# A change to a kernel

A Trainium2 kernel in raw Bass. Each change is traced through the code before it is run; then its result is given, and at the end why.

## The inputs

From the reference program:

~~~python
D_MODEL = 1024
BATCH = 1
SEQ = 1024
DEPTH = 1
DEC_BATCH = 8
DEC_SEQ = 1
PAST_LEN = 4096
PAGE_SIZE = 128
MEM_LEN = 256
CONV_CH = 512
CONV_WIDTH = 31
SWA_HEADS = 8
SWA_KV_HEADS = 2
SWA_GROUP = SWA_HEADS // SWA_KV_HEADS
SWA_HEAD_DIM = 64
WINDOW = 128
BLOCK = WINDOW
SWA_SCALE = SWA_HEAD_DIM ** -0.5
MEM_HEADS = 4
MEM_HEAD_DIM = 128
MEM_SCALE = MEM_HEAD_DIM ** -0.5
REL_BUCKETS = 32
REL_MAX_DIST = 128
PEER_HEADS = 8
PEER_N_KEYS = 128
PEER_N_EXPERTS = PEER_N_KEYS * PEER_N_KEYS
PEER_DK = 128
PEER_DK_HALF = PEER_DK // 2
PEER_TOPK = 16
PEER_BLOCK = 128
N_BRANCH = 3
EPS = 1e-6
NEG_INF = -1e30
W_GLU = 2 * CONV_CH
W_Q = SWA_HEADS * SWA_HEAD_DIM
W_KV = SWA_KV_HEADS * SWA_HEAD_DIM
W_QM = MEM_HEADS * MEM_HEAD_DIM
W_GATE = N_BRANCH * D_MODEL
IN_COLS = W_GLU + W_Q + 2 * W_KV + W_QM + W_GATE
IN_SPLITS = (W_GLU, W_GLU + W_Q, W_GLU + W_Q + W_KV, W_GLU + W_Q + 2 * W_KV, W_GLU + W_Q + 2 * W_KV + W_QM)
~~~

The reference program's inputs, by name, type and shape:

~~~text
x_prompt: float32 [1, 1024, 1024]
x_sample: float32 [8, 1, 1024]
cache_conv: float32 [1, 8, 30, 512]
cache_swa_k: float32 [1, 8, 128, 2, 64]
cache_swa_v: float32 [1, 8, 128, 2, 64]
cache_mem_k: float32 [1, 8, 256, 4, 128]
cache_mem_v: float32 [1, 8, 256, 4, 128]
mem_prompt: float32 [1, 256, 1024]
rel_bias_table: float32 [32, 8]
norm1_g: float32 [1, 1024]
w_in: float32 [1, 1024, 5376]
conv_dw_w: float32 [1, 31, 512]
conv_dw_b: float32 [1, 512]
conv_ln_g: float32 [1, 512]
conv_ln_b: float32 [1, 512]
w_conv_out: float32 [1, 512, 1024]
swa_sinks: float32 [1, 8]
w_swa_out: float32 [1, 512, 1024]
mem_norm_g: float32 [1, 1024]
w_mem_kv: float32 [1, 1024, 1024]
w_mem_out: float32 [1, 512, 1024]
w_out: float32 [1, 1024, 1024]
norm2_g: float32 [1, 1024]
peer_w_q: float32 [1, 1024, 1024]
peer_keys: float32 [1, 8, 2, 128, 64]
peer_w_down: float32 [1, 16384, 1024]
peer_w_up: float32 [1, 16384, 1024]
final_norm_g: float32 [1024]
~~~

## The kernel

This version passes the check below. Parts that the changes do not touch are left out, as marked.

~~~python
from contextlib import ExitStack
import concourse.bass as bass
from concourse import mybir
import math
import numpy as np
ALU = mybir.AluOpType
ACT = mybir.ActivationFunctionType
AX = mybir.AxisListType
F32 = mybir.dt.float32
U32 = mybir.dt.uint32
P = 128
D = 1024
# ... lines 13 to 15 left out
KD = D // P
NT = SEQ // P
GC = T // 3
MEM = 256
CH = 512
# ... lines 21 to 30 left out
HEADS = 8
TOPK = 16
SLOTS = HEADS * TOPK
# ... lines 34 to 38 left out
DRING = 8
URING = 4
SEL_OPS = HEADS * 24 + 4
def build_kernel(nc, x_prompt, x_sample, xT, memT, w_chunks, w_gates, w_o, w_q, keysT, bias_tab, onehot, sinks_bc,
                 sinks_s, g1, gm, g2, gf, conv_w, conv_b, ln_g, ln_b, cacheT, cache_conv, cache_k, cache_v,
                 cache_kT, memkT, cache_mv, w_down, w_up,
# ... lines 45 to 47 left out
    scratch_x1 = nc.dram_tensor("scratch_x1", (T, D), F32, kind="Internal").ap()
    scratch_xb = nc.dram_tensor("scratch_xb", (NB, D), F32, kind="Internal").ap()
    scratch_sc = nc.dram_tensor("scratch_sc", (NB * HEADS, 2 * NKEYS), F32, kind="Internal").ap()
    scratch_ids = nc.dram_tensor("scratch_ids", (NB, SLOTS), U32, kind="Internal").ap()
    scratch_gate = nc.dram_tensor("scratch_gate", (NB, SLOTS), F32, kind="Internal").ap()
    with ExitStack() as ctx:
# ... lines 54 to 56 left out
        def sem(name):
            return ctx.enter_context(nc.semaphore(name))
        def at(offset, *shape):
            n = math.prod(shape)
            v = arena[:, offset:offset + n]
# ... lines 62 to 88 left out
        MG = 32768
        mergedT = at(MG, NT, KD, P)
        mergedS = at(MG + NT * KD * P, KD, NB)
        RG = MG + KD * T
# ... lines 93 to 95 left out
        def wait_loop(eng, sem, value):
            if isinstance(value, int) and value <= 0:
                return
            eng.wait_ge(sem, value)
            if not isinstance(value, int):
                eng.sem_inc(passed, 1)
# ... lines 102 to 126 left out
        with nc.Block() as block:
            @block.sync
            def _(sp):
# ... lines 130 to 145 left out
            def _(pool):
# ... lines 147 to 158 left out
            def _(act):
# ... lines 160 to 167 left out
                act.activation(std.rearrange("p (g n) -> p g n", g=3), groups(0), ACT.Sqrt, bias=eps,
                               scale=1.0 / D).then_inc(std_ready, 1)
                act.activation(stdm, psum[:, 3, 0:MEM], ACT.Sqrt, bias=eps, scale=1.0 / D).then_inc(std_ready, 1)
                for i, (kind, c) in enumerate(CHUNKS):
                    if kind == "a":
                        continue
                    act.wait_ge(chunk_done, i + 1)
                    src = groups(i % 2)
                    if kind == "b":
# ... lines 177 to 182 left out
                        continue
                    if kind == "k":
                        act.activation(kN[:, 0, :], psum[:, 6, 0:P], ACT.Copy)
                        act.activation(kN[0:NB, 1, :], psum[0:NB, 6, P:2 * P], ACT.Copy)
                        dst = kT[:, P:P + T].rearrange("p (g n) -> p g n", g=3)
                    elif kind == "v":
                        for b in range(2):
                            act.activation(vN[:, 1 + 4 * b:5 + 4 * b, :],
                                           psum[:, 3 * (i % 2) + b, :].rearrange("p (t n) -> p t n", n=P), ACT.Copy)
# ... lines 192 to 196 left out
                    act.activation(dst, src, ACT.Copy).then_inc(set_free[i % 2], 1)
            @block.tensor
            def _(pe):
# ... lines 200 to 210 left out
                for i, (kind, c) in enumerate(CHUNKS):
# ... lines 212 to 216 left out
                    for k in range(KD):
                        if i == 0:
                            pe.wait_ge(h_ready, k + 1)
                        first, last = k == 0, k == KD - 1
                        if kind in ("a", "b", "k", "q", "qm"):
                            for g in range(3):
                                mm = pe.matmul(psum[:, s + g, 0:GC], w[:, k, :], hT[:, k, g * GC:(g + 1) * GC],
                                               start=first, stop=last)
# ... lines 225 to 249 left out
            def _(dve):
# ... lines 251 to 257 left out
                for k in range(KD):
                    dve.scalar_tensor_tensor(out=hT[:, k, :], in0=hT[:, k, :], scalar=g1s[:, k:k + 1], in1=std,
                                             op0=ALU.mult, op1=ALU.mult).then_inc(h_ready, 1)
                link(dve.reciprocal(stdm, stdm))
                for k in range(KD):
                    dve.scalar_tensor_tensor(out=mT[:, k, :], in0=mT[:, k, :], scalar=gms[:, k:k + 1], in1=stdm,
                                             op0=ALU.mult, op1=ALU.mult).then_inc(h_ready, 1)
                for c in range(NC):
                    dve.wait_ge(chunk_done, 2 * c + 2)
                    dve.wait_ge(sig_ready, c + 1)
                    dve.tensor_tensor(uT[:, c, HALO:HALO + T].rearrange("p (g n) -> p g n", g=3), groups(1),
                                      sig[:, c % 2, :].rearrange("p (g n) -> p g n", g=3), ALU.mult)\
# ... lines 270 to 273 left out
                for c in range(NC):
                    acc = yT[:, c, 0:SEQ]
                    link(dve.tensor_scalar(acc, uT[:, c, 0:SEQ], cw[:, c, 0:1], cb[:, c:c + 1], ALU.mult, ALU.add))
                    for t in range(1, TAPS):
                        link(dve.scalar_tensor_tensor(out=acc, in0=uT[:, c, t:t + SEQ], scalar=cw[:, c, t:t + 1],
                                                      in1=acc, op0=ALU.mult, op1=ALU.add))
                    link(dve.tensor_copy(us[:, c, :, HALO], uT[:, c, HALO + SEQ:HALO + T]))
                    link(dve.tensor_tensor(prod, us[:, c], cw[:, c, :].unsqueeze(1).broadcast_to([P, NB, TAPS]),
                                           ALU.mult))
                    link(dve.tensor_reduce(yT[:, c, SEQ:T], prod, AX.X, ALU.add))
                    link(dve.tensor_scalar(yT[:, c, SEQ:T], yT[:, c, SEQ:T], cb[:, c:c + 1], None, ALU.add))
# ... lines 285 to 297 left out
        with nc.Block() as block:
            @block.tensor
            def _(pe):
# ... lines 301 to 317 left out
            def _(dve):
                for g in range(3):
                    dve.wait_ge(lsum, g + 1)
                    for c in range(NC):
                        y = yT[:, c, g * GC:(g + 1) * GC]
                        dve.scalar_tensor_tensor(out=y, in0=psum[:, g, 0:GC], scalar=-1.0 / CH, in1=y,
                                                 op0=ALU.mult, op1=ALU.add).then_inc(lcent, 1)
                dve.wait_ge(lcent, 3 * NC)
                for g in range(3):
# ... lines 327 to 329 left out
                    for c in range(NC):
                        y = yT[:, c, g * GC:(g + 1) * GC]
                        dve.tensor_tensor(y, y, lnstd[:, g, :], ALU.mult).then_inc(lnorm, 1)
            @block.scalar
            def _(act):
# ... lines 335 to 339 left out
                act.activation(lastu[0:HALO], psum[0:HALO, 6, :].rearrange("p (c n) -> p c n", c=NC), ACT.Copy)\
                   .then_inc(u_rows, 1)
                act.activation(lastsu[0:NB], psum[0:NB, 7, :].rearrange("p (c n) -> p c n", c=NC), ACT.Copy)\
# ... lines 343 to 354 left out
            def _(sp):
# ... lines 356 to 384 left out
        QM = 30400
# ... lines 386 to 442 left out
        with nc.Block() as block:
            @block.sync
            def _(sp):
# ... lines 446 to 455 left out
                skew = bass.AP(tensor=scratch_line.tensor, offset=0, ap=[[1, P], [LINE, HEADS], [1, 2 * P]])
                sp.dma_start(flipped, skew).then_inc(bias_here, 16)
                for c in range(4):
                    src = bass.AP(tensor=scratch_line.tensor, offset=((c // 2) * 4 + c % 2) * LINE + P - 1,
# ... lines 460 to 479 left out
            def _(pool):
# ... lines 481 to 490 left out
                for c in range(NC):
                    qm_d = bass.AP(tensor=arena.ap().tensor if callable(arena.ap) else arena, offset=QM + c * NB,
                                   ap=[[52100, P], [33, NB]])
                    pool.tensor_copy(qm_d, qT[:, c, SEQ:T]).then_inc(masked, 1)
                    qmm_d = bass.AP(tensor=arena.ap().tensor if callable(arena.ap) else arena,
                                    offset=QM + 256 + 33 * c * NB, ap=[[52100, P], [33, NB]])
# ... lines 497 to 500 left out
            def _(pe):
# ... lines 502 to 623 left out
            def _(dve):
# ... lines 625 to 631 left out
                for s in range(NU + 1):
                    if s >= 1:
                        m, g = (s - 1) // WG, (s - 1) % WG
                        dve.wait_ge(cgate, s)
                        dve.tensor_tensor(mergedT[:, 2 * g:2 * g + 2, m, :], csig.rearrange("p (t n) -> p t n", t=2),
                                          psum[:, 7, 2 * P:4 * P].rearrange("p (t n) -> p t n", t=2), ALU.mult)\
                           .then_inc(ctaken, 1)
                    if s < NU:
# ... lines 640 to 645 left out
                        if kind == "swa":
                            bb = (bias if n else bias0)[:, 4 * hf:4 * hf + 4, :]
                            link(dve.scalar_tensor_tensor(out=prob[:, b], in0=S, scalar=SCALE, in1=bb,
                                                          op0=ALU.mult, op1=ALU.add))
# ... lines 650 to 652 left out
                            dve.tensor_scalar(nm[:, b], mx[:, b], -1.0, None, ALU.mult).then_inc(pre_done, 1)
                        else:
                            link(dve.tensor_reduce(mx[:, b], S, AX.X, ALU.max))
                            dve.tensor_scalar(nm[:, b], mx[:, b], -MSCALE, None, ALU.mult).then_inc(pre_done, 1)
                    if s >= 1:
# ... lines 658 to 660 left out
                        if units[u][0] == "swa":
                            link(dve.tensor_tensor(rs[:, b], rs[:, b], es[:, b], ALU.add))
                        link(dve.reciprocal(rd[:, b], rs[:, b]))
                        dve.tensor_tensor(prob[:, b], prob[:, b],
                                          rd[:, b].unsqueeze(2).broadcast_to([P, 4, 2 * P]), ALU.mult)\
# ... lines 666 to 669 left out
                link(dve.scalar_tensor_tensor(out=sw, in0=psum[0:32, 0:2, 0:WIN + 1], scalar=SCALE,
                                              in1=bias_s[0:32], op0=ALU.mult, op1=ALU.add))
# ... lines 672 to 674 left out
                dve.tensor_scalar(nms[0:32], mxs[0:32], -1.0, None, ALU.mult).then_inc(smax, 1)
                dve.wait_ge(kr_used, NB)
                link(dve.tensor_reduce(mxm[0:32], psum[0:32, 2, 0:MEM], AX.X, ALU.max))
                dve.tensor_scalar(nmm[0:32], mxm[0:32], -MSCALE, None, ALU.mult).then_inc(smax, 1)
                dve.wait_ge(sexp, 2)
                link(dve.tensor_tensor(rss[0:32], rss[0:32], ess[0:32], ALU.add))
                link(dve.reciprocal(rds[0:32], rss[0:32]))
                dve.tensor_tensor(sw, sw, rds[0:32].unsqueeze(2).broadcast_to([32, 2, WIN + 1]), ALU.mult)\
                   .then_inc(snorm, 1)
                link(dve.reciprocal(rdm[0:32], rsm[0:32]))
                dve.tensor_scalar(psm[0:32], psm[0:32], rdm[0:32], None, ALU.mult).then_inc(snorm, 1)
            @block.scalar
            def _(act):
                act.wait_ge(line_mm, 1)
                act.activation(line[0:HEADS, 0:LINE - 1], psum[0:HEADS, 7, 0:LINE - 1], ACT.Copy)\
                   .then_inc(line_ready, 1)
                act.wait_ge(mk_turned, 1)
                for t in range(2):
                    act.activation(memKT[:, :, t * P:(t + 1) * P],
                                   psum[:, 4 + t, :].rearrange("p (h n) -> p h n", h=NC), ACT.Copy)\
# ... lines 695 to 697 left out
                act.activation(bias, turned_back, ACT.Copy).then_inc(bias_ready, 1)
                act.activation(bias0[:, :, P:2 * P], turned_back[:, :, P:2 * P], ACT.Copy).then_inc(bias_ready, 1)
                for s in range(NU + 2):
# ... lines 701 to 718 left out
                    if 1 <= s <= NU:
# ... lines 720 to 723 left out
                        act.activation(probT[:, u % 2],
                                       psum[:, 4:6, :].rearrange("p b (i n) -> p (b i) n", n=P), ACT.Copy)\
                           .then_inc(tev_done, 1)
                    if s >= 2:
# ... lines 728 to 736 left out
                        act.activation(dst, src, ACT.Copy).then_inc(o_done, 1)
# ... lines 738 to 747 left out
                act.activation(pst, psum[:, 4, 0:64].rearrange("p (j r) -> p j r", j=2), ACT.Copy).then_inc(scopy, 1)
                act.activation(pmt, psum[:, 4, 64:128].rearrange("p (j r) -> p j r", j=2), ACT.Copy)\
                   .then_inc(scopy, 1)
                act.activation(pslast[0:1], psum[0:1, 5, 0:64].rearrange("p (j r) -> p j r", j=2), ACT.Copy)\
# ... lines 752 to 754 left out
                act.activation(qT[:, :, SEQ:T], psum[:, 6, 0:32].rearrange("p (c b) -> p c b", b=NB), ACT.Copy)\
                   .then_inc(so, 1)
                act.wait_ge(vr_used, NB)
                act.activation(qmT[:, :, SEQ:T], psum[:, 7, 0:32].rearrange("p (c b) -> p c b", b=NB), ACT.Copy)\
# ... lines 759 to 775 left out
        def columns(v, first, tiles):
            return v[:, first:first + tiles * P].rearrange("p (t n) -> p t n", t=tiles) if tiles else \
                v[:, first:first + NB].rearrange("p (t n) -> p t n", t=1)
        with nc.Block() as block:
            @block.sync
            def _(sp):
# ... lines 782 to 787 left out
            def _(pe):
                for i, (m, br, g) in enumerate(pairs):
# ... lines 790 to 794 left out
                    first, n = groups3[g]
                    cols = slice(first, first + n)
# ... lines 797 to 804 left out
            def _(act):
                for i, (m, br, g) in enumerate(pairs):
# ... lines 807 to 813 left out
            def _(dve):
                n_add = 0
                for i, (m, br, g) in enumerate(pairs):
# ... lines 817 to 821 left out
                    if br:
                        dve.tensor_tensor(gprod[:, i % 2, 0:n], gsig[:, i % 2, 0:n], value[:, 0:n], ALU.mult)\
                           .then_inc(taken, 1)
                        dve.wait_ge(taken, i + 1)
                        for out, first, tiles in merged_parts(m, g):
                            dve.tensor_tensor(out, out, columns(gprod[:, i % 2, :], first, tiles), ALU.add)\
                               .then_inc(added, 1)
                            n_add += 1
                    else:
                        parts = merged_parts(m, g)
                        for out, first, tiles in parts:
                            dve.tensor_tensor(out, columns(gsig[:, i % 2, :], first, tiles),
                                              columns(value, first, tiles), ALU.mult)\
                               .then_inc(taken if out is parts[-1][0] else added, 1)
                        n_add += len(parts) - 1
        xb = at(0, NT, D)
        wq = at(8192, KD, D)
        keys = at(16384, HEADS, 2 * NKEYS)
        scur = at(18432, HEADS, 2, NKEYS)
        xcur = at(20480, D)
        x1cur = at(21504, D)
        gfb = at(22528, D)
        ybuf = at(23552, D)
# ... lines 845 to 861 left out
        idN = at(E1 + 1792, SLOTS).bitcast(U32)
        idD = at(E1 + 1920, SLOTS).bitcast(U32)
        idU = at(E1 + 2048, SLOTS).bitcast(U32)
        gateN = at(E1 + 2176, HEADS, TOPK)
        gateD = at(E1 + 2304, SLOTS)
        dots = at(E1 + 2432, SLOTS)
        coef = at(E1 + 2560, SLOTS)
        gel = at(E1 + 2688, SLOTS)
        diag = at(E1 + 2816, 4, P)
        xnext = at(E1 + 3328, D)
        assert E1 + 3328 + D <= MG
        wo = at(RG, KD, D)
        x1s = at(RG + 8192, D)
        xbs = at(RG + 9216, D)
        xin = at(21504, 2, D)
        g2b = at(23552, D)
        rowD = at(MG, DRING, D)
        rowU = at(MG + DRING * D, URING, D)
        R2 = NB * HEADS
        st2 = small[:, 320:352]
        st3 = small[:, 352:400]
        hsum, hrec = st3[:, 0:8], st3[:, 8:16]
# ... lines 884 to 890 stand in the diff
        x1_std = sem("x1_std")
        x1_rec = sem("x1_reciprocal")
        xb_done = sem("xb_done")
        wq_here = sem("peer_w_q_here")
        key_zero = sem("key_zero")
        xnext_ready = sem("next_x_copied")
        xT_done = sem("xb_turned")
# ... lines 898 to 901 left out
        sc_copied = sem("peer_scores_copied")
        smp_out = sem("sample_rows_out")
        sel = sem("select_step")
        sel_exp = sem("select_exp")
        xcur_here = sem("block_x_copied")
        ids_ready = sem("expert_lists_ready")
        gD = [sem(f"down_rows_here{i}") for i in range(DRING)]
        gU = [sem(f"up_rows_here{i}") for i in range(URING)]
        dot_done = sem("dots_done")
# ... lines 911 to 943 left out
        def copy_xT(act, r):
            act.activation(xbT[:, :, 0:r], psum[:, 4:6, :].rearrange("p b (k n) -> p (b k) n", n=P)[:, :, 0:r],
                           ACT.Copy).then_inc(xT_copied, 1)
        def copy_q(act, r):
            act.activation(pqT[:, :, 0:r], psum[:, 6:8, :].rearrange("p b (k n) -> p (b k) n", n=P)[:, :, 0:r],
                           ACT.Copy).then_inc(pq_copied, 1)
        def copy_scores(act, dst, r):
            act.activation(dst[0:r].rearrange("p (b h) n -> p b (h n)", b=4), psum[0:r, 4:8, :], ACT.Copy)\
               .then_inc(sc_copied, 1)
# ... lines 953 to 961 left out
        def select_head_ids(link, p, svh, sih, sfh, bh, cih, ijh, ijfh, pk, idh):
            dve = nc.vector
            cd, c2 = cand[0:p], cand2[0:p]
            link(dve.tensor_tensor(cd, svh[:, 0, :].unsqueeze(2).broadcast_to([p, TOPK, TOPK]),
                                   svh[:, 1, :].unsqueeze(1).broadcast_to([p, TOPK, TOPK]), ALU.add))
# ... lines 967 to 980 left out
            link(dve.tensor_tensor(o2, o1, sfh.unsqueeze(2).broadcast_to(full), ALU.mult))
            link(dve.tensor_reduce(pk, o2, AX.X, ALU.add))
            link(dve.scalar_tensor_tensor(out=idh, in0=pk[:, 0, :], scalar=float(NKEYS), in1=pk[:, 1, :],
                                          op0=ALU.mult, op1=ALU.add))
        def linker(dve, first):
            k = [0]
            def link(ins):
                k[0] += 1
                ins.then_inc(sel, 1)
                wait_loop(dve, sel, first + k[0])
            return link
        gate_full = [P, HEADS, TOPK]
        def block_keys(link, h):
            select_head_keys(link, P, scur[:, h], sv[:, h], si[:, h])
        def block_ids(link, h):
            select_head_ids(link, P, sv[:, h], si[:, h], sif[:, h], best[:, h], ci[:, h], ij[:, h], ijf[:, h],
                            pick[:, h], idN[:, h * TOPK:(h + 1) * TOPK])
        def gates_shift(link):
            link(nc.vector.tensor_tensor(gateN, best, best[:, :, 0:1].broadcast_to(gate_full), ALU.subtract))
        def gates_norm(link):
# ... lines 1001 to 1011 stand in the diff
                        sp.wait_ge(xb_done, n - 1)
                    if n < NT:
                        sp.dma_start(xin[:, n % 2, :], x_prompt[n * P:(n + 1) * P, :]).then_inc(x_here[n % 2], 16)
                    else:
                        sp.dma_start(x1s[0:NB, :], x_sample).then_inc(x_here[0], 16)
                    if n == 1:
                        sp.dma_start(wq, w_q).then_inc(wq_here, 16)
# ... lines 1019 to 1024 left out
                          .then_inc(x1_out[(n - 1) % 2], 16)
                sp.wait_ge(x1_done, NT + 1)
                sp.dma_start(scratch_x1[SEQ:T, :], x1s[0:NB, :]).then_inc(x1_out[0], 16)
                sp.wait_ge(xb_done, NT + 1)
                sp.dma_start(scratch_xb, xbs[0:NB, :]).then_inc(smp_out, 16)
                sp.wait_ge(smp_out, 16)
                sp.wait_ge(x1_out[0], 16 * 5)
                sp.wait_ge(x1_out[1], 16 * 4)
# ... lines 1033 to 1048 stand in the diff
                                           wo[:, k, h * 512:(h + 1) * 512], start=(k == 0), stop=(k == KD - 1))
                    mm.then_inc(o_mm, 1)
                    if n == 1:
                        pe.wait_ge(xb_done, 1)
                        turn_x(pe, xb[:, 0, :], P)
                        pe.wait_ge(wq_here, 48)
                        pe.wait_ge(xT_copied, 1)
                        for h in range(HEADS):
                            query_head(pe, h, P)
                        pe.wait_ge(pq_copied, 1)
                        score_keys(pe, P)
# ... lines 1060 to 1066 stand in the diff
                    dve.wait_ge(o_mm, n + 1)
                    dve.wait_ge(x_here[n % 2], 16 * (n // 2 + 1))
                    dve.tensor_tensor(x1.rearrange("p (h n) -> p h n", h=2), x1.rearrange("p (h n) -> p h n", h=2),
                                      psum[0:r, 2 * (n % 2):2 * (n % 2) + 2, :], ALU.add).then_inc(x1_done, 1)
                    dve.wait_ge(x1_std, n + 1)
                    dve.reciprocal(st2[0:r, n:n + 1], st2[0:r, n:n + 1]).then_inc(x1_rec, 1)
# ... lines 1073 to 1085 stand in the diff
            @block.scalar
            def _(act):
                act.wait_ge(initialised, 5)
                for n in range(NT + 1):
                    r = tile_rows(n)
                    x1 = xin[:, n % 2, :] if n < NT else x1s[0:NB, :]
                    dst = xb[:, n, :] if n < NT else xbs[0:NB, :]
                    s_ = st2[0:r, n:n + 1]
                    act.wait_ge(x1_done, n + 1)
                    act.activation(dst, x1, ACT.Square, accum_out=s_).then_inc(x1_sq, 1)
# ... lines 1096 to 1112 stand in the diff
        idcols = at(G0 + 288, NB).bitcast(U32)
        gatecols, dcols, ccols, gcols = (at(G0 + 296 + 8 * i, NB) for i in range(4))
        cmask = at(G0 + 328, NB, NB)
        ys = at(G0 + 1024, D)
        ysq = at(G0 + 2048, D)
        acc = at(G0 + 4096, D)
        x1keep = at(G0 + 3072, D)
        xbc = at(0, NB, D)
# ... lines 1121 to 1127 left out
        SAMPLE_DOWN = (NT * SLOTS // DRING + 1) * 16
# ... lines 1129 to 1135 left out
        sy = sem("sample_y")
        sysq = sem("sample_y_squared")
        systd = sem("sample_y_std")
        AT_SUM, AT_COEF2, AT_OUT = 1, 8, 12
        AT_KEYS = {16 + 10 * h: h for h in range(HEADS)}
        AT_IDS = {21 + 10 * h: h for h in range(HEADS)}
        AT_COEF1, AT_GATES, AT_GATES_NORM = 74, 98, 112
        AT_LISTS2, AT_LISTS1 = 24, 96
# ... lines 1144 to 1149 stand in the diff
                    eng.wait_ge(up_dve, j // URING)
                else:
                    eng.wait_ge(up_done, FIRST_LAST + (j // URING - 1) * (URING - 1) + j % URING + 1)
            else:
                wait_loop(eng, up_done, (it - 1) * SLOTS + j - URING + 1)
        KEYS_READ = 24 * (HEADS - 1) + 10
        with nc.Block() as block:
# ... lines 1157 to 1163 left out
            def kind(it):
                if not isinstance(it, int):
                    return True, True, True, None, True
                return it < NT, it >= 1, it + 1 < NT, it + 2 <= NT, it >= 2
            @block.gpsimd
            def _(pool):
                def step(it):
                    down, up, _, _, _ = kind(it)
                    last = isinstance(it, int) and it == NT
                    for j in range(SLOTS):
                        if j == AT_LISTS2 and up:
# ... lines 1175 to 1200 stand in the diff
                                .then_inc(gD[j % DRING], 16)
                        if last and j == 8:
                            pool.wait_ge(lists_in, 32)
                            for b in range(NB):
                                pool.indirect_dma_start(rowD[:, b, :], None, w_down,
                                                        bass.IndirectOffsetOnAxis(ap=idcols[:, b:b + 1], axis=0))\
                                    .then_inc(gD[b], 16)
                        if last and j == 36:
                            for b in range(NB):
                                pool.wait_ge(sdot, b + 1)
                                pool.indirect_dma_start(rowD[:, b, :], None, w_up,
# ... lines 1212 to 1218 stand in the diff
                def sum_up(it):
                    wait_loop(dve, up_done, (it - 1) * SLOTS if not isinstance(it, int) or it <= NT else NT * SLOTS - SLOTS // URING)
                    wait_loop(dve, x1_here, (it - 1) * 16)
                    wait_loop(dve, y_out, (it - 2) * 16)
                    dve.tensor_tensor(ybuf.rearrange("p (h n) -> p h n", h=2),
                                      x1cur.rearrange("p (h n) -> p h n", h=2), psum[:, 0:2, :], ALU.add)\
                       .then_inc(y_sum, 1)
                def norm_out(it):
# ... lines 1227 to 1229 left out
                    dve.scalar_tensor_tensor(out=ybuf, in0=ybuf, scalar=mrec, in1=gfb, op0=ALU.mult,
                                             op1=ALU.mult).then_inc(y_ready, 1)
                def second_half(it):
                    wait_loop(dve, gelu2, it)
                    dve.tensor_tensor(coef[:, HALF:], gel[:, HALF:], gateD[:, HALF:], ALU.mult).then_inc(coef2, 1)
                    wait_loop(dve, coef2, it)
                    if kind(it)[0]:
                        dve.tensor_copy(gateD, gateN.rearrange("p h k -> p (h k)")).then_inc(gates_moved, 1)
                def step(it):
# ... lines 1239 to 1244 stand in the diff
                        if j == AT_SUM and write:
                            sum_up(it)
                        if j == AT_COEF2 and up:
# ... lines 1248 to 1271 stand in the diff
                            dve.wait_ge(ss_here, 32)
                            select_head_keys(link2, R2, ssc[0:R2], sv[0:R2, 0], si[0:R2, 0])
                        if samples_chosen and j == 50:
                            select_head_ids(link2, R2, sv[0:R2, 0], si[0:R2, 0], sif[0:R2, 0], best[0:R2, 0],
                                            ci[0:R2, 0], ij[0:R2, 0], ijf[0:R2, 0], pick[0:R2, 0], ids_s[0:R2])
                            link2(dve.tensor_scalar(gg, best[0:R2, 0, :], best[0:R2, 0, 0:1], None, ALU.subtract))
                        if samples_chosen and j == 96:
                            dve.wait_ge(sx, 1)
# ... lines 1280 to 1285 stand in the diff
                        dve.tensor_tensor_reduce(rowD[:, j % DRING, :], rowD[:, j % DRING, :], xcur, 1.0, 0.0,
                                                 ALU.mult, ALU.add, dots[:, j:j + 1]).then_inc(dot_done, 1)
                k = [0]
                def link2(ins):
                    k[0] += 1
                    ins.then_inc(sel2, 1)
                    dve.wait_ge(sel2, k[0])
# ... lines 1293 to 1299 left out
                for j in range(URING - 1, SLOTS, URING):
                    q = j // URING
                    dve.wait_ge(gU[URING - 1], ((NT - 1) * (SLOTS // URING) + q + 1) * 16)
                    row = rowU[:, URING - 1, :]
                    if q == 0:
                        dve.tensor_scalar(acc, row, coef[:, j:j + 1], None, ALU.mult).then_inc(up_dve, 1)
                    else:
                        dve.wait_ge(up_dve, q)
                        dve.scalar_tensor_tensor(out=acc, in0=row, scalar=coef[:, j:j + 1], in1=acc, op0=ALU.mult,
                                                 op1=ALU.add).then_inc(up_dve, 1)
                    if q == 4:
                        dve.wait_ge(xbc_here, 16 * NB)
                    if 4 <= q < 8:
                        for b in (2 * q - 8, 2 * q - 7):
                            dve.wait_ge(gD[b], SAMPLE_DOWN)
                            dve.tensor_tensor_reduce(rowD[:, b, :], rowD[:, b, :], xbc[:, b, :], 1.0, 0.0, ALU.mult,
                                                     ALU.add, dcols[:, b:b + 1]).then_inc(sdot, 1)
                    if q == 12:
                        dve.wait_ge(sgel, 1)
                        dve.wait_ge(lists_in, 32)
                        dve.tensor_tensor(ccols, gcols, gatecols, ALU.mult).then_inc(scoef, 1)
# ... lines 1321 to 1324 left out
                    if q == 22:
                        dve.wait_ge(sup, NB)
                        dve.tensor_tensor(ys[0:NB].rearrange("p (h n) -> p h n", h=2),
                                          x1keep[0:NB].rearrange("p (h n) -> p h n", h=2), psum[0:NB, 2:4, :],
                                          ALU.add).then_inc(sy, 1)
                    if q == 26:
# ... lines 1331 to 1333 left out
                        dve.scalar_tensor_tensor(out=ys[0:NB], in0=ys[0:NB], scalar=mrec[0:NB], in1=gfb[0:NB],
                                                 op0=ALU.mult, op1=ALU.mult).then_inc(sy, 1)
                dve.wait_ge(sy, 3)
                dve.wait_ge(up_dve, SLOTS // URING)
                dve.wait_ge(x1_here, NT * 16)
                dve.tensor_tensor(x1cur, x1cur, acc, ALU.add).then_inc(up_dve, 1)
                dve.wait_ge(up_dve, SLOTS // URING + 1)
# ... lines 1341 to 1343 left out
            def _(act):
                def squares(it):
# ... lines 1346 to 1348 left out
                    act.activation(msq, msq, ACT.Sqrt, bias=eps, scale=1.0 / D).then_inc(y_std, 1)
                def step(it):
                    down, up, select, score, write = kind(it)
                    if score is None:
                        score = it_scores[0]
                    last = isinstance(it, int) and it == NT
                    samples = isinstance(it, int) and it + 2 == NT
                    samples_chosen = isinstance(it, int) and it + 1 == NT
                    r = NB if samples else P
                    if isinstance(it, int) and it == 0:
# ... lines 1359 to 1364 left out
                    for j in range(SLOTS):
                        if j == 2 and score and not samples:
                            act.activation(xnext, xb[:, bass.ds(it + 2, 1), :].rearrange("p a d -> p (a d)"),
                                           ACT.Copy).then_inc(xnext_ready, 1)
                        if j == 4 and up:
                            wait_loop(act, dot_done, it * SLOTS)
                            wait_loop(act, coef2, it - 1)
                            act.activation(gel[:, HALF:], dots[:, HALF:], ACT.Gelu).then_inc(gelu2, 1)
# ... lines 1373 to 1380 left out
                        if j == 70 and down:
                            wait_loop(act, dot_done, it * SLOTS + HALF)
                            if up:
                                wait_loop(act, coef1, it)
                            act.activation(gel[:, :HALF], dots[:, :HALF], ACT.Gelu).then_inc(gelu1, 1)
                        if j == 94 and score:
                            wait_loop(act, sc_done, it + 3)
                            wait_loop(act, sel, (it + 1) * SEL_OPS + KEYS_READ)
                            copy_scores(act, scs if samples else scur_heads, r)
                        if j == 106 and select:
                            wait_loop(act, sel, (it + 2) * SEL_OPS - 3)
# ... lines 1392 to 1395 left out
                        if last and j == 40:
                            act.wait_ge(sdot, NB)
                            act.activation(gcols, dcols, ACT.Gelu).then_inc(sgel, 1)
                        if last and j == 98:
# ... lines 1400 to 1402 left out
                            act.activation(msq[0:NB], msq[0:NB], ACT.Sqrt, bias=eps[0:NB], scale=1.0 / D)\
                               .then_inc(systd, 1)
                        if up:
                            if j == 0:
                                wait_loop(act, coef1, it)
                            if j == HALF:
                                wait_loop(act, coef2, it)
                            if on_dve(it, j):
                                continue
                            wait_row_used(act, it, j)
                            act.activation(diag[:, j % 4, :], ident, ACT.Copy, scale=coef[:, j:j + 1])\
                               .then_inc(diag_ready, 1)
                    if select:
                        wait_loop(act, dot_done, (it + 1) * SLOTS)
                        act.activation(xcur, xb[:, bass.ds(it + 1, 1), :].rearrange("p a d -> p (a d)"),
                                       ACT.Copy).then_inc(xcur_here, 1)
# ... lines 1419 to 1428 left out
            def _(pe):
                def step(it):
                    down, up, _, score, _ = kind(it)
                    if score is None:
                        score = True
                    last = isinstance(it, int) and it == NT
                    samples = isinstance(it, int) and it + 2 == NT
                    r = NB if samples else P
                    if isinstance(it, int) and it == 0:
                        turn_x(pe, xb[:, 1, :], P)
# ... lines 1439 to 1443 left out
                    for j in range(SLOTS):
                        if score and j == 8:
                            if not samples:
                                wait_loop(pe, xnext_ready, it + 1)
                            wait_loop(pe, sc_copied, it + 2)
# ... lines 1449 to 1456 left out
                        if last and j == 64:
                            pe.wait_ge(smask, NB + 1)
                            for b in range(NB):
                                pe.wait_ge(gD[b], SAMPLE_UP)
                                for h in range(2):
                                    mm = pe.matmul(psum[0:NB, 2 + h, :], cmask[:, b, :],
                                                   rowD[:, b, h * 512:(h + 1) * 512], start=(b == 0),
                                                   stop=(b == NB - 1))
                                mm.then_inc(sup, 1)
                        if up:
                            if j == 0:
                                wait_loop(pe, y_sum, it - 1)
                            if on_dve(it, j):
                                continue
                            wait_loop(pe, gU[j % URING], ((it - 1) * (SLOTS // URING) + j // URING + 1) * 16)
                            if last:
                                pe.wait_ge(diag_ready, FIRST_LAST + j // URING * (URING - 1) + j % URING + 1)
                            else:
                                wait_loop(pe, diag_ready, (it - 1) * SLOTS + j + 1)
                            for h in range(2):
                                mm = pe.matmul(psum[:, h, :], diag[:, j % 4, :],
                                               rowU[:, j % URING, h * 512:(h + 1) * 512],
                                               start=(j == 0), stop=(j == (SLOTS - 2 if last else SLOTS - 1)))
# ... lines 1480 to 1487 left out
            def _(sp):
                def fetch_x1(it):
                    wait_loop(sp, y_std, it - 2)
                    sp.dma_start(x1cur, scratch_x1[bass.ds((it - 2) * P, P), :]).then_inc(x1_here, 16)
                def write_block(it):
                    wait_loop(sp, y_ready, it - 1)
                    sp.dma_start(y_prompt[bass.ds((it - 2) * P, P), :], ybuf).then_inc(y_out, 16)
# ... lines 1495 to 1499 left out
                sp.dma_start(gfb, bass.AP(tensor=gf.tensor, offset=gf.offset, ap=[[0, P], [1, D]])).then_inc(gf_here, 16)
# ... lines 1501 to 1505 left out
                sp.wait_ge(sc_copied, NT + 1)
# ... lines 1507 to 1520 left out
                sp.wait_ge(dot_done, NT * SLOTS)
                for b in range(NB):
                    sp.dma_start(xbc[:, b, :], bass.AP(tensor=scratch_xb.tensor, offset=b * D, ap=[[0, P], [1, D]]))\
# ... lines 1524 to 1530 left out
        with nc.Block() as block:
            @block.sync
            def _(sp):
                sp.wait_ge(stores, n_stores[0])
_NAMES = ["x_prompt", "x_sample", "xT", "memT", "w_chunks", "w_gates", "w_o", "w_q", "keysT", "bias_tab", "onehot",
          "sinks_bc", "sinks_s", "g1", "gm", "g2", "gf", "conv_w", "conv_b", "ln_g", "ln_b", "cacheT", "cache_conv",
          "cache_k", "cache_v", "cache_kT", "memkT", "cache_mv", "w_down", "w_up"]
_OUTS = [((SEQ, D), (1, SEQ, D)), ((NB, D), (NB, 1, D)), ((HALO, CH), (1, 1, HALO, CH)),
# ... lines 1539 to 1552 left out
def lay_out(x_prompt, x_sample, cache_conv, cache_swa_k, cache_swa_v, cache_mem_k, cache_mem_v, mem_prompt,
            rel_bias_table, norm1_g, w_in, conv_dw_w, conv_dw_b, conv_ln_g, conv_ln_b, w_conv_out, swa_sinks,
            w_swa_out, mem_norm_g, w_mem_kv, w_mem_out, w_out, norm2_g, peer_w_q, peer_keys, peer_w_down,
# ... lines 1556 to 1561 left out
    q0, k0 = 2 * CH, 2 * CH + 512
    v0, m0, gate0 = k0 + P, k0 + 2 * P, k0 + 2 * P + 512
    start = {"a": 0, "b": CH, "k": k0, "v": v0, "qm": m0}
# ... lines 1565 to 1575 left out
    for m in range(KD):
        for br in range(3):
            g = slices(w[:, gate0 + br * D + m * P:gate0 + br * D + (m + 1) * P])
            gates.append(np.concatenate([g, slices(outs[br][:, m * P:(m + 1) * P])], axis=1))
    order = [2 * hf + cc + 4 * j for hf in range(2) for j in range(2) for cc in range(2)]
    sinks = swa_sinks[0]
    return {
# ... lines 1583 to 1585 left out
        "w_o": slices(w_out[0]), "w_q": slices(peer_w_q[0]),
# ... lines 1587 to 1589 left out
        "sinks_s": np.repeat(sinks.reshape(2, 4).T, NB, axis=0),
        "g1": norm1_g[0].reshape(KD, P).T, "gm": mem_norm_g[0].reshape(KD, P).T,
        "g2": norm2_g[0], "gf": final_norm_g,
# ... lines 1593 to 1600 left out
        "w_down": peer_w_down[0], "w_up": peer_w_up[0],
    }
def kernel(**inputs):
# ... lines 1604 to 1612 left out
    for i, (shape, _) in enumerate(_OUTS):
# ... lines 1614 to 1616 left out
    return tuple(r.results[0][f"out_{i}"].reshape(full) for i, (_, full) in enumerate(_OUTS))
~~~

## The check

Each version is built for the chip and then run in the instruction-level simulator with its race detector on. The run must end, and the outputs must be finite and agree with the reference within bounds. A version can fail by a data race, a semaphore race, a deadlock, NaN or inf, wrong values, a read of memory that it has not written, or a refusal by the build. The simulator fills memory that was never written with NaN and refuses most reads of bytes that still belong to an earlier tile.

## Change 1, to the kernel above

~~~diff
--- before.py
+++ after.py
@@ -884,7 +884,9 @@
         msq, mrec = st3[:, 16:17], st3[:, 17:18]
         x1_out = [sem("x1_out0"), sem("x1_out1")]
         x_here = [sem("x_here0"), sem("x_here1")]
-        wo_here = sem("w_out_here")
+        wo_here = [sem(f"w_out{i}_here") for i in range(4)]
+        g2_here = sem("second_gain_here")
+        WO_SLICES = ((0, 1), (1, 2), (2, 4), (4, KD))
         o_mm = sem("out_product")
         x1_done = sem("x1_done")
         x1_sq = sem("x1_squared")
@@ -1001,11 +1003,13 @@
             link(nc.vector.tensor_reduce(hsum, gateN, AX.X, ALU.add))
             link(nc.vector.reciprocal(hrec, hsum))
             link(nc.vector.tensor_tensor(gateN, gateN, hrec.unsqueeze(2).broadcast_to(gate_full), ALU.mult))
+        HALF = SLOTS // 2
         with nc.Block() as block:
             @block.sync
             def _(sp):
-                sp.dma_start(wo, w_o).then_inc(wo_here, 16)
-                sp.dma_start(g2b, bass.AP(tensor=g2.tensor, offset=g2.offset, ap=[[0, P], [1, D]])).then_inc(wo_here, 16)
+                for i, (k0, k1) in enumerate(WO_SLICES):
+                    sp.dma_start(wo[:, k0:k1, :], w_o[:, k0:k1, :]).then_inc(wo_here[i], 16)
+                sp.dma_start(g2b, bass.AP(tensor=g2.tensor, offset=g2.offset, ap=[[0, P], [1, D]])).then_inc(g2_here, 16)
                 for n in range(NT + 1):
                     if n >= 2 and n < NT:
                         sp.wait_ge(x1_out[n % 2], 16 * (n // 2))
@@ -1033,16 +1037,30 @@
             @block.gpsimd
             def _(pool):
                 pool.memset(keys, 0.0).then_inc(key_zero, 1)
-                pool.wait_ge(sel, SEL_OPS - 4)
-                pool.tensor_copy(idD, idN).then_inc(ids_ready, 1)
+                pool.wait_ge(sel, 24 * HEADS // 2)
+                pool.tensor_copy(idD[:, :HALF], idN[:, :HALF]).then_inc(ids_ready, 1)
+                pool.wait_ge(ids_ready, 1)
+                for j in range(HALF):
+                    if j < DRING:
+                        pool.wait_ge(o_mm, j + 1)
+                    else:
+                        pool.wait_ge(dot_done, j - DRING + 1)
+                    pool.indirect_dma_start(rowD[:, j % DRING, :], None, w_down,
+                                            bass.IndirectOffsetOnAxis(ap=idD[:, j:j + 1], axis=0))\
+                        .then_inc(gD[j % DRING], 16)
+                pool.wait_ge(sel, 24 * HEADS)
+                pool.tensor_copy(idD[:, HALF:], idN[:, HALF:]).then_inc(ids_ready, 1)
             @block.tensor
             def _(pe):
-                pe.wait_ge(wo_here, 32)
                 for n in range(NT + 1):
                     r = tile_rows(n)
                     if n >= 2:
                         pe.wait_ge(x1_done, n - 1)
                     for k in range(KD):
+                        if n == 0:
+                            for i, (k0, _) in enumerate(WO_SLICES):
+                                if k == k0:
+                                    pe.wait_ge(wo_here[i], 16)
                         for h in range(2):
                             mm = pe.matmul(psum[0:r, 2 * (n % 2) + h, :],
                                            mergedT[:, n, k, :] if n < NT else mergedS[:, k, :],
@@ -1060,7 +1078,7 @@
             @block.vector
             def _(dve):
                 link = linker(dve, 0)
-                for n in range(NT + 1):
+                def residual_and_norm(n):
                     r = tile_rows(n)
                     x1 = xin[:, n % 2, :] if n < NT else x1s[0:NB, :]
                     dst = xb[:, n, :] if n < NT else xbs[0:NB, :]
@@ -1073,13 +1091,29 @@
                     dve.wait_ge(x1_rec, n + 1)
                     dve.scalar_tensor_tensor(out=dst, in0=x1, scalar=st2[0:r, n:n + 1], in1=g2b[0:r, :],
                                              op0=ALU.mult, op1=ALU.mult).then_inc(xb_done, 1)
-                    if n >= 2:
-                        if n == 2:
-                            dve.wait_ge(sc_copied, 1)
-                        for h in ((0, 1) if n == 2 else (n - 1,)):
-                            block_keys(link, h)
-                            block_ids(link, h)
+                def dots_of_block_0(first, last):
+                    for j in range(first, last):
+                        dve.wait_ge(gD[j % DRING], (j // DRING + 1) * 16)
+                        dve.tensor_tensor_reduce(rowD[:, j % DRING, :], rowD[:, j % DRING, :], xcur, 1.0, 0.0,
+                                                 ALU.mult, ALU.add, dots[:, j:j + 1]).then_inc(dot_done, 1)
+                dve.wait_ge(g2_here, 16)
+                for n in range(2):
+                    residual_and_norm(n)
+                dve.wait_ge(sc_copied, 1)
+                for h in range(HEADS // 2):
+                    block_keys(link, h)
+                    block_ids(link, h)
+                    if h % 2:
+                        residual_and_norm(2 + h // 2)
+                dve.wait_ge(xcur_here, 1)
+                for n in range(4, NT + 1):
+                    residual_and_norm(n)
+                    dots_of_block_0(DRING * (n - 4), DRING * (n - 3))
+                    if n < HEADS:
+                        block_keys(link, n)
+                        block_ids(link, n)
                 gates_shift(link)
+                dots_of_block_0(5 * DRING, HALF)
                 dve.wait_ge(sel_exp, 1)
                 gates_norm(link)
                 dve.tensor_copy(gateD, gateN.rearrange("p h k -> p (h k)")).then_inc(gates_moved, 1)
@@ -1096,17 +1130,17 @@
                     act.wait_ge(x1_sq, n + 1)
                     act.activation(s_, s_, ACT.Sqrt, bias=eps[0:r], scale=1.0 / D).then_inc(x1_std, 1)
                     if n == 1:
+                        act.wait_ge(xb_done, 1)
+                        act.activation(xcur, xb[:, 0, :], ACT.Copy).then_inc(xcur_here, 1)
                         act.wait_ge(xT_done, 1)
                         copy_xT(act, P)
                         act.wait_ge(pq_done, 1)
                         copy_q(act, P)
                         act.wait_ge(sc_done, 1)
                         copy_scores(act, scur_heads, P)
-                act.activation(xcur, xb[:, 0, :], ACT.Copy).then_inc(xcur_here, 1)
                 act.wait_ge(sel, SEL_OPS - 3)
                 act.activation(gateN, gateN, ACT.Exp).then_inc(sel_exp, 1)
         G0 = MG + (DRING + URING) * D
-        HALF = SLOTS // 2
         ssc = at(G0, 2, NKEYS)
         ids_s = at(G0 + 256, TOPK).bitcast(U32)
         gate_s = at(G0 + 272, TOPK)
@@ -1144,6 +1178,8 @@
         FIRST_LAST = (NT - 1) * SLOTS
         def on_dve(it, j):
             return isinstance(it, int) and it == NT and j % URING == URING - 1
+        def begun(it, j):
+            return isinstance(it, int) and it == 0 and j < HALF
         def wait_row_used(eng, it, j):
             if isinstance(it, int) and it == NT and j >= URING:
                 if on_dve(it, j):
@@ -1175,26 +1211,26 @@
                             wait_loop(pool, up_done, (it - 1) * SLOTS)
                             wait_loop(pool, dot_done, it * SLOTS)
                             pool.tensor_copy(idU[:, HALF:], idD[:, HALF:]).then_inc(ids_ready, 1)
-                            wait_loop(pool, ids_ready, it * 4)
+                            wait_loop(pool, ids_ready, it * 4 + 1)
                             wait_loop(pool, sel, (it + 1) * SEL_OPS if not last else NT * SEL_OPS)
                             pool.tensor_copy(idD[:, HALF:], idN[:, HALF:]).then_inc(ids_ready, 1)
-                            wait_loop(pool, ids_ready, it * 4 + 1)
+                            wait_loop(pool, ids_ready, it * 4 + 2)
                         if j == AT_LISTS1 and down:
                             wait_loop(pool, dot_done, it * SLOTS + HALF)
                             if up:
                                 wait_loop(pool, up_done, (it - 1) * SLOTS + HALF)
                             pool.tensor_copy(idU[:, :HALF], idD[:, :HALF]).then_inc(ids_ready, 1)
-                            wait_loop(pool, ids_ready, it * 4 + 2)
+                            wait_loop(pool, ids_ready, it * 4 + 3)
                             if kind(it)[2]:
                                 wait_loop(pool, sel, (it + 1) * SEL_OPS + 24 * HEADS // 2)
                             pool.tensor_copy(idD[:, :HALF], idN[:, :HALF]).then_inc(ids_ready, 1)
-                            wait_loop(pool, ids_ready, it * 4 + 3)
+                            wait_loop(pool, ids_ready, it * 4 + 4)
                         if up:
                             wait_row_used(pool, it, j)
                             pool.indirect_dma_start(rowU[:, j % URING, :], None, w_up,
                                                     bass.IndirectOffsetOnAxis(ap=idU[:, j:j + 1], axis=0))\
                                 .then_inc(gU[j % URING], 16)
-                        if down:
+                        if down and not begun(it, j):
                             wait_loop(pool, dot_done, it * SLOTS + j - DRING + 1)
                             pool.indirect_dma_start(rowD[:, j % DRING, :], None, w_down,
                                                     bass.IndirectOffsetOnAxis(ap=idD[:, j:j + 1], axis=0))\
@@ -1212,7 +1248,7 @@
                                                         bass.IndirectOffsetOnAxis(ap=idcols[:, b:b + 1], axis=0))\
                                     .then_inc(gD[b], 16)
                 pool.memset(cmask, 0.0).then_inc(smask, 1)
-                pool.wait_ge(ids_ready, 1)
+                pool.wait_ge(ids_ready, 2)
                 steps(step, pool)
             @block.vector
             def _(dve):
@@ -1239,6 +1275,11 @@
                     down, up, select, _, write = kind(it)
                     link = linker(dve, (it + 1) * SEL_OPS) if select else None
                     samples_chosen = isinstance(it, int) and it + 1 == NT
+                    at_keys, at_ids, at_gates, at_gates_norm = AT_KEYS, AT_IDS, AT_GATES, AT_GATES_NORM
+                    if isinstance(it, int) and it == 0:
+                        at_keys = {HALF + 7 * h: h for h in range(HEADS)}
+                        at_ids = {HALF + 7 * h + 3: h for h in range(HEADS)}
+                        at_gates, at_gates_norm = SLOTS - 8, SLOTS - 2
                     if not down:
                         return
                     for j in range(SLOTS):
@@ -1248,24 +1289,24 @@
                             second_half(it)
                         if j == AT_OUT and write:
                             norm_out(it)
-                        if select and j in AT_KEYS:
-                            if AT_KEYS[j] == 0:
+                        if select and j in at_keys:
+                            if at_keys[j] == 0:
                                 wait_loop(dve, sc_copied, it + 2)
-                            block_keys(link, AT_KEYS[j])
-                        if select and j in AT_IDS:
-                            if AT_IDS[j] == 0 and up:
-                                wait_loop(dve, ids_ready, it * 4 - 1)
-                            if AT_IDS[j] == HEADS // 2:
-                                wait_loop(dve, ids_ready, it * 4 + 1)
-                            block_ids(link, AT_IDS[j])
+                            block_keys(link, at_keys[j])
+                        if select and j in at_ids:
+                            if at_ids[j] == 0 and up:
+                                wait_loop(dve, ids_ready, it * 4)
+                            if at_ids[j] == HEADS // 2:
+                                wait_loop(dve, ids_ready, it * 4 + 2)
+                            block_ids(link, at_ids[j])
                         if j == AT_COEF1:
                             wait_loop(dve, gelu1, it + 1)
                             wait_loop(dve, gates_moved, it + 1)
                             dve.tensor_tensor(coef[:, :HALF], gel[:, :HALF], gateD[:, :HALF], ALU.mult)\
                                .then_inc(coef1, 1)
-                        if select and j == AT_GATES:
+                        if select and j == at_gates:
                             gates_shift(link)
-                        if select and j == AT_GATES_NORM:
+                        if select and j == at_gates_norm:
                             wait_loop(dve, sel_exp, it + 2)
                             gates_norm(link)
                         if samples_chosen and j == 40:
@@ -1280,6 +1321,8 @@
                             link2(dve.tensor_reduce(hsum[0:R2, 0:1], gg, AX.X, ALU.add))
                             link2(dve.reciprocal(hrec[0:R2, 0:1], hsum[0:R2, 0:1]))
                             link2(dve.tensor_scalar(gg, gg, hrec[0:R2, 0:1], None, ALU.mult))
+                        if begun(it, j):
+                            continue
                         if j == 0:
                             wait_loop(dve, xcur_here, it + 1)
                         wait_loop(dve, gD[j % DRING], (it * (SLOTS // DRING) + j // DRING + 1) * 16)
~~~

### Trace

**1. Hunks in order, no judgement.**
- `wo_here` becomes four semaphores, `g2_here` and `WO_SLICES` are new.
- `HALF` moves up, and SP loads `wo` in slices 0-1, 1-2, 2-4, 4-8.
- Pool in the w_out block copies the first half of `idD`, gathers 64 rows into `rowD`, then copies the second half. It uses `sel`, `ids_ready`, `o_mm`, `dot_done` and `gD`.
- PE waits per slice for tile 0.
- DVE is reordered: residuals, selection of heads, and dots 0..63 of block 0.
- ACT writes `xcur` at n == 1.
- `begun` is added and the `ids_ready` counts shift by one. Block 0 in the main loop gets its own positions for keys, ids and gates.

**2. Sliced `wo`.** PE at n = 0 waits `wo_here[i]` at k = 0, 1, 2 and 4. Slice 2 covers k = 2, 3 and slice 3 covers k = 4..7. Each semaphore takes one DMA of 16, so the full 16 means its data has landed. `g2b` was formerly covered by PE's wait of 32 on a shared semaphore. Its reader in DVE now has `dve.wait_ge(g2_here, 16)` before `residual_and_norm(0)`. Closed.

**3. Are the bytes of `rowD` free in this block?** `rowD = at(MG, DRING, D)` and `mergedT = at(MG, NT, KD, P)` share their base. One tile of `mergedT` is 8*128 = 1024 elements, so slot j is exactly `mergedT[:, j]`. PE reads that for tile j. Pool's `pool.wait_ge(o_mm, j + 1)` for j < 8 covers this, because `o_mm` rises once per tile on the last matmul and matmuls complete in program order. Slots end at 40960, where `mergedS` begins, so tile 8 is untouched. For memory the guard is right: slot 7 needs o_mm >= 8.

**4. `idD` and `sel`.** Each head takes 24 steps, so `sel` >= 96 means heads 0..3, which is `idN[:, :64]`. `ids_ready` >= 1 then stands before the gathers. At 192 the second half is copied. DVE issues heads 0..3 before n = 4, so this wait is met early. Closed.

**5. `xcur`.** It occupies 20480..21504, between `scur` (which ends at 20480) and `xin` (which starts at 21504). ACT writes it after `xb_done` >= 1, which is tile 0's norm. DVE waits `xcur_here` >= 1 before its dots. No cycle: ACT needs only residual(0), residual(1)'s x1 sum and earlier work.

**6. Can all engines advance through the new DVE order?** DVE's order is residual 0, 1; heads 0, 1; residual 2; heads 2, 3; residual 3; then for n = 4: residual 4, dots 0..7, head 4; then n = 5 and so on. PE's rule is `if n >= 2: pe.wait_ge(x1_done, n - 1)`, and `x1_done` rises once per residual.
- Tile 2 needs x1_done 1, tile 3 needs 2: met by residuals 0 and 1.
- Tile 4 needs 3, tile 5 needs 4: met by residuals 2 and 3.
- Tile 6 needs 5: met once residual 4 has run.
- Tile 7 needs 6, so residual 5 must have run.

After residual 4, x1_done = 5. PE finishes tiles 0..6, so o_mm = 7, and PE stops before tile 7.

**7. What do dots 0..7 need at that point?** `dots_of_block_0(DRING * (n - 4), DRING * (n - 3))` with n = 4 is the range 0..8. Each j waits `gD[j % DRING]` >= 16.
- j = 0: pool needs o_mm 1, met; the row arrives and the dot runs.
- j = 4: pool needs o_mm 5, met.
- j = 6: pool needs o_mm 7, met after tile 6.
- j = 7: pool needs o_mm 8, which is tile 7.

Tile 7 needs x1_done 6, which is residual 5. Residual 5 stands in DVE's stream after dot 7, at n = 5. DVE is held at `dve.wait_ge(gD[7], 16)`, since that DMA has not been issued. The circle is DVE dot 7 -> pool gather 7 -> PE tile 7 -> DVE residual 5.

**8. Could another increment break the circle?** `o_mm` rises only by `mm.then_inc(o_mm, 1)` after the k loop, one per n; DVE's own `o_mm, n + 1` agrees. `x1_done` rises only in the residual's add; SP's final wait of NT + 1 = 9 over nine tiles agrees. `gD[7]` has no earlier DMA in this kernel's printed lines, and its main-loop counts start from one per ring round. SP and ACT only wait on these counts. Nothing breaks it, and no timing changes it, since every count is fixed.

**9. Main loop, briefly.** `ids_ready` enters at 2. Block 0's first-half lists bring it to 3 and 4, and it = 1 brings 5, 6, 7, 8, matching `it * 4 + 1..4`. DVE's waits of `it * 4` and `it * 4 + 2` name the copies that read `idN`. At it = 0, ids of head 3 come at j = 88, before pool's list wait at j = 96 blocks gather 96. Gates shift at 120 gives sel 389, which ACT's wait at 106 asks for, and the norm at 126 follows. `gD` for j = 64 waits 9*16, with eight arrivals from the earlier block. Consistent, but not reached.

**10. Weighing.** Memory ownership and counts hold. The `o_mm` guard for slot 7, together with PE's two-tile PSUM ring fed by `x1_done`, makes a four-step cycle at n = 4 that every schedule meets. The semaphore total cannot be formed from the printed lines; the change adds four. The forecast is a hang in the w_out block, with `o_mm` at 7 and `x1_done` at 5.

Verdict before the run: it deadlocks (chance of passing: 3 in 100).

### Result

The version deadlocked.

~~~text
DeadlockException: Deadlock detected!
simulate(): machine quiescent with 64 timeline(s) still parked — deadlock:
  core 0 I-4789: parked on SemWait { wait: SyncWait { sync_type: semaphore, id: 192, ant_name: Some("x1_done"), wait_mode: sem_ge_imm, wait_value: Some(6), wait_reg: None }, receive_overhead_ns: 0 }
  core 0 I-4841: parked on SemWait { wait: SyncWait { sync_type: semaphore, id: 191, ant_name: Some("out_product"), wait_mode: sem_ge_imm, wait_value: Some(8), wait_reg: None }, receive_overhead_ns: 8 }
  core 0 I-5277: parked on SemWait { wait: SyncWait { sync_type: semaphore, id: 192, ant_name: Some("x1_done"), wait_mode: sem_ge_imm, wait_value: Some(6), wait_reg: None }, receive_overhead_ns: 29 }
[cut]
~~~

## Trying a fix

Steps 6 to 8 found this circle. I-4789 and I-5277 are parked on `x1_done` >= 6, which only residual 5 supplies; I-4841 waits `out_product` >= 8, matching gather 7's `o_mm` wait. The message is cut there. Residual 5 must precede dot 7.

~~~diff
--- before.py
+++ after.py
@@ -1107,6 +1107,8 @@
                         residual_and_norm(2 + h // 2)
                 dve.wait_ge(xcur_here, 1)
+                residual_and_norm(4)
                 for n in range(4, NT + 1):
-                    residual_and_norm(n)
+                    if n < NT:
+                        residual_and_norm(n + 1)
                     dots_of_block_0(DRING * (n - 4), DRING * (n - 3))
                     if n < HEADS:
~~~

Residuals 4 and 5 now precede dots 0..7, so `x1_done` reaches 6, tile 7 runs, `o_mm` reaches 8 and gather 7 issues. Residuals keep their order, each runs once, and no count or buffer changes. Later gathers wait only on earlier dots. The remaining risk lies in the main loop's shifted `ids_ready` counts and new positions, never reached before; their arithmetic agrees on recount. Chance of passing: 85 in 100.

The patched version passed the check.

The run confirms that dot 7's circle is gone and that the main loop's shifted counts hold; the patched version was not run on a chip. The patch cures the fault and keeps the early gathers and dots. It gives up some freedom: each batch up to n = 7 now also stands behind the next residual. Moving residual 5 alone ahead of dots 0..7 would do, since later gathers ask for no further `o_mm`.

## Why change 1 failed

A wait can be met only if no increment it needs stands behind it in a chain that leads back to the same wait. The rule comes from the code's own waits. The earlier kernel's vector stream had no wait on a gather between its residuals, so no tile of the tensor engine was held up by a gather. A chip would hang too (not run): the Trainium skill's page on debugging hangs names unsatisfiable semaphore waits as a cause.

The trace in hindsight. The forecast was right and reached the real cause; steps 6 and 7 decided it. Recounted and holding: `rowD` slots of 1024 elements matching `mergedT` tiles, `sel` at 96 and 192, `sel` 389 at the gates shift, and the `ids_ready` sequence up to 8. The patched version's passing run supports steps 2 to 5 and 9; the failing run stopped before the main loop, which step 9 concerns. Step 10's semaphore total rested on left-out lines; the patched version still has the four added ones and builds.

To carry over. When consumer work is interleaved into a stream that also feeds the producer, count for each step the highest index whose buffer can come free with only the increments that stand earlier in that stream; here a batch one dot too long closed a cycle.
